# A change to a kernel

A Trainium2 kernel in raw Bass. Each change is traced through the code before it is run; then its result is given, and at the end why.

## The inputs

From the reference program:

~~~python
D_MODEL = 1024
BATCH = 1
SEQ = 256
DEPTH = 2
NORM_EPS = 1e-6
CONV_WIDTH = 4
DN_HEADS = 4
DN_HEAD_DIM = 128
DN_WIDTH = DN_HEADS * DN_HEAD_DIM
DN_CHUNK = 64
MB_HEADS = 4
MB_HEAD_DIM = 128
MB_WIDTH = MB_HEADS * MB_HEAD_DIM
MB_BLOCK = 256
MB_TOP_K = 3
MB_QUERY_BLOCK = 16
MB_SCALE = MB_HEAD_DIM ** -0.5
ROPE_THETA = 500000.0
ROPE_DIMS = MB_HEAD_DIM // 4
LRU_WIDTH = 512
LRU_GROUPS = 8
LRU_GROUP_DIM = LRU_WIDTH // LRU_GROUPS
LRU_C = 8.0
N_BRANCH = 3
FFN_HIDDEN = -(-8 * D_MODEL // (3 * 256)) * 256
IN_SPLIT_WIDTHS = (DN_WIDTH, DN_WIDTH, DN_WIDTH, DN_WIDTH, DN_HEADS, DN_HEADS,
                   MB_WIDTH, MB_WIDTH, MB_WIDTH, LRU_WIDTH, LRU_WIDTH, N_BRANCH * D_MODEL)
IN_COLS = sum(IN_SPLIT_WIDTHS)
kernel_name = 'hybrid_deltanet_moba_rglru_block'
~~~

The reference program's inputs, by name, type and shape:

~~~text
x: float32 [1, 256, 1024]
norm_mix: float32 [2, 1024]
w_in: float32 [2, 1024, 7688]
b_gate: float32 [2, 3072]
dn_conv: float32 [2, 4, 1536]
dn_a_log: float32 [2, 4]
dn_dt_bias: float32 [2, 4]
dn_norm: float32 [2, 128]
dn_out: float32 [2, 512, 1024]
mb_out: float32 [2, 512, 1024]
lru_conv_w: float32 [2, 4, 512]
lru_conv_b: float32 [2, 512]
lru_w_r: float32 [2, 8, 64, 64]
lru_b_r: float32 [2, 512]
lru_w_i: float32 [2, 8, 64, 64]
lru_b_i: float32 [2, 512]
lru_lambda: float32 [2, 512]
lru_out: float32 [2, 512, 1024]
w_o: float32 [2, 1024, 1024]
norm_ffn: float32 [2, 1024]
ffn_in: float32 [2, 1024, 5632]
ffn_down: float32 [2, 2816, 1024]
norm_final: float32 [1024]
~~~

## The kernel

This version passes the check below. Parts that the changes do not touch are left out, as marked.

~~~python
from contextlib import ExitStack
import numpy as np
import concourse.bass as bass
from concourse import mybir
F32 = mybir.dt.float32
F32R = mybir.dt.float32r
I32 = mybir.dt.int32
ALU = mybir.AluOpType
ACT = mybir.ActivationFunctionType
AX = mybir.AxisListType.X
P = 128
D = 1024
T = 256
L = 2
HEADS = 4
HD = 128
SUB = 64
TAPS = 4
EPS = 1e-6
FFN = 2816
KT = D // P
HALF = 1024
C_IN = 30
C_Y = 6
C_WO = 4
PAIRS = FFN // 256
C_FFN = 3 * PAIRS
CH = C_IN + C_Y + C_WO + C_FFN
NH = 2 * CH
FFN0 = C_IN + C_Y + C_WO
RING = 5
AHEAD = RING - 1
ROOT = -27.0 / 1024
MV0 = 26
CONVS, LX = (2, 3, 0, 1, 4, 5), (12, 13)
AT = {2: 4, 6: 6, 3: 8, 7: 10, 0: 12, 8: 14, 1: 16, 9: 18, 4: 20, 14: 22, 5: 24, 12: 30, 13: 32, 15: 34}
GATE0 = 36
FM = sorted(AT, key=AT.get)
CHUNK = {AT[c] // 2: c for c in FM}
TQ, TK, TV, TMQ, TMK, TMV, TLX, TLY, TZ, TG = 0, 4, 8, 12, 16, 20, 24, 28, 32, 36
NT = 60
OFF = {}
def _place(names):
    at = 0
    for name, n in names:
        OFF[name] = at
        at += n
    return at
NPAR = _place([("conv", 16 * TAPS), ("convb", 4), ("br", 4), ("bi", 4), ("lam", 4),
               ("dnorm", 1), ("alog", 4), ("dtb", 4), ("wr", 512), ("wi", 512)])
CON = {}
# ... lines 52 to 56 left out
NCON = _at
class Signal:
    def __init__(self, sem, name, known):
        self.sem, self.name = sem, name
        self.marks = known.get(name, {})
        self.n, self.new, self.layer = 0, {}, -1
    def up(self, step=None, layer=None):
        self.n += 1
        if step is not None:
            self.mark(step, layer)
        return self.sem, 1
    def mark(self, step, layer=None):
        self.new[self.layer if layer is None else layer, step] = self.n
    def at(self, layer, step):
        return self.sem, self.marks.get((layer, step), 1)
    def last(self, back=0):
        return self.sem, self.n - back
def build(nc, wstream, params, gbias, consts, norms, final, x_in, ident_in, ab_in, mixture, turned, probs, out, known):
    ctx = ExitStack()
    with ctx:
        def sb(name, shape, dt=F32):
            return ctx.enter_context(nc.sbuf_tensor(name, shape, dt))
        def sem(name):
            return ctx.enter_context(nc.semaphore(name))
# ... lines 81 to 87 left out
        bhi = sb("bhi", [P, 12, T], F32R)
        blo = sb("blo", [P, 12, T], F32R)
        con = sb("con", [P, NCON])
        ident = sb("ident", [P, P])
        par = sb("par", [P, NPAR])
        nrm = sb("nrm", [P, 2 * L * KT])
        tmp = sb("tmp", [P, 2, 2 * T])
        tmq = sb("tmq", [P, 2 * T])
        Tm = sb("Tm", [P, 8, SUB])
        Rm = sb("Rm", [P, 8, SUB])
        Rs = sb("Rs", [P, 4, SUB])
        inv = sb("inv", [P, 8, P])
        attnT = sb("attnT", [P, 8, P])
        Vb = sb("Vb", [P, 8, HD])
        Kend = sb("Kend", [P, HEADS, HD])
        small = sb("small", [P, 308])
        wab = sb("wab", [P, KT, 16], F32R)
        rab = sb("rab", [P, L, KT, 8])
        bank = [ctx.enter_context(nc.psum_tensor(f"bank{i}", [P, 512], F32)) for i in range(8)]
        loaded_raw = [sem(f"loaded_raw{i}") for i in range(RING)]
        loaded_x = [sem(f"loaded_x{i}") for i in range(2)]
        loaded_final, loaded_ident = sem("loaded_final"), sem("loaded_ident")
        loaded_gb = [sem(f"loaded_gb{i}") for i in range(2)]
        loaded_con, loaded_nrm, loaded_par, loaded_ab = (sem(n) for n in ("loaded_con", "loaded_nrm", "loaded_par", "loaded_ab"))
        stored = sem("stored")
        written_mix, loaded_mix = sem("written_mix"), sem("loaded_mix")
        written_hid, loaded_hid = sem("written_hid"), sem("loaded_hid")
        written_probs, loaded_probs = sem("written_probs"), sem("loaded_probs")
        PE = Signal(sem("tensor_done"), "pe", known)
        DV = Signal(sem("vector_done"), "dv", known)
        AC = Signal(sem("scalar_done"), "ac", known)
        PO = Signal(sem("gpsimd_done"), "po", known)
        signals = (PE, DV, AC, PO)
        block = ctx.enter_context(nc.Block())
        def c_(name, n=None, p=slice(0, P)):
            return con[p, CON[name]:CON[name] + n]
        def p_(name, i=0, n=1, p=slice(0, P)):
            return par[p, OFF[name] + i:OFF[name] + i + n]
        sm = {}
        at = 0
        for name, n in [("gcol", 8), ("bcol", 8), ("egc", 8), ("gneg", 8), ("mx", 8), ("rs", 8),
                        ("brh", 4), ("bih", 4), ("sp2", 4), ("sp4n", 4), ("nwh", 1), ("anex", 4), ("hr", 2), ("s2r", 2),
                        ("s4", 4), ("wn", 2), ("un", 2), ("v", 12), ("vabs", 12), ("e", 12), ("s", 12), ("s2", 12), ("acc", 12),
                        ("g", 8), ("ss", 2), ("nr", 2), ("ssk", 8), ("ssq", 8), ("sso", 8), ("kw", 8), ("kb", 8), ("kr", 8),
                        ("vsc", 8), ("qe", 8), ("ro", 8), ("n0", 16), ("n1", 16)]:
            sm[name] = small[:, at:at + n]
            at += n
        assert at <= 308
        def tiles(t, n, p=slice(0, P)):
            return proj[p, t:t + n, :]
        def flat(ap):
            return ap.rearrange("p a b -> p (a b)")
        def mat(t):
            return flat(tiles(t, 2)).rearrange("p (g c) -> p g c", g=8)
        def wide(t, n):
            return flat(tiles(t, n)).rearrange("p (g c) -> p g c", c=P)
        def over(ap, n):
            return ap.unsqueeze(1).broadcast_to([ap.shape[0], n, ap.shape[1]])
        def each(ap, n):
            return ap.unsqueeze(2).broadcast_to([ap.shape[0], ap.shape[1], n])
        ROT, AB, E1, NC, N01, CM, XM = 48, 44, 36, 40, 42, 44, 46
        SQJ, XS = 52, 36
        PR, PT, VTOK = 48, 54, 8
# ... lines 151 to 153 left out
        MIX, GB = 0, (16, 18)
        JUNK, FINAL, XW = 44, TZ, 8
# ... lines 156 to 159 left out
        def b3(i, g):
            return bank[i][:, :].rearrange("p (g c) -> p g c", g=g)
        def ffn_half(f):
            if f < 4:
                return "gu", 0, f
            j, r = divmod(f - 4, 6)
            if j == PAIRS - 1:
                return "dn", j, r
            return ("gu", j + 1, r) if r < 4 else ("dn", j, r - 4)
        def ffn_done(j):
            return 6 * j + 2 if j else 4
        def ffn_turned(j):
            return 6 * j + 6 if j < PAIRS - 1 else 6 * j + 3
        TH, HID = 0, 4
        LASTF = 6 * (PAIRS - 1) - 2
        LASTK = 2 * FFN0 + LASTF
        CONV_AT = tuple(AT[c] + 2 for c in CONVS)
        NM = L * NH
        def raw_of(m):
            return raw[:, m % RING, :]
        def whi_of(m):
            return whi[:, m % RING, :]
        def wlo_of(m):
            return wlo[:, m % RING, :]
        def y_bank(i):
            return 2 * (i % 2)
        def gate_bank(e, t):
            return bank[6 * (e % 2) + t]
        def gate_tiles(e, t):
            return flat(tiles(TG + 4 * e + 2 * t, 2))
        def mix_tiles(t, hf):
            return flat(tiles(MIX + 4 * t + 2 * hf, 2))
        def mix_turned(hf, i):
            return bank[i][:, :] if hf else flat(tiles(MIXT + 2 * i, 2))
        def gu_bank(j, t):
            return bank[(2 * j - 2 + t) % 3 if j else 4 + t]
        def in_bank(c):
            return bank[FM.index(c) % 2]
        def in_copied(c):
            if c in CONVS:
                return DV, ("conv", CONVS.index(c))
            if c in LX:
                return DV, ("xc", LX.index(c))
            return AC, ("in", c)
        def by_transfer(j):
            return 1 <= j < PAIRS - 1
        def hid_turned(j):
            return flat(tiles(HID + 2 * (j % 2), 2)) if by_transfer(j) else bank[3][:, :]
        def hid_count(l, j):
            return l * (PAIRS - 2) + j
        def xt_of(kt, t):
            return bank[6 + kt // 4][:, (kt % 4) * P:(kt % 4 + 1) * P] if t else bank[kt // 2][:, (kt % 2) * P:(kt % 2 + 1) * P]
        def landed(m):
            return loaded_raw[m % RING], 16 * (m // RING + 1)
        @block.sync
        def _(sp):
            def load(m):
                if m >= RING:
                    sp.wait_ge(*DV.at("w", ("lo", m - RING)))
                sp.dma_start(raw_of(m), wstream[m // 2, :, (m % 2) * HALF:(m % 2 + 1) * HALF]).then_inc(loaded_raw[m % RING], 16)
# ... lines 220 to 231 left out
            for l in range(L):
# ... lines 233 to 235 left out
                for k in range(NH):
# ... lines 237 to 261 left out
                                             flat(tiles(MIX32 + 2 * t, 2, slice(32 * a, 32 * a + 32))).rearrange("c (b r) -> c b r", r=32)).then_inc(written_mix, 16)
                        sp.wait_ge(written_mix, 128 * (l + 1))
                        sp.dma_start(tiles(MIXT, 4), mixture.rearrange("(f b) c t -> (b c) f t", f=4)).then_inc(loaded_mix, 16)
                    if l * NH + k + RING < NM:
                        load(l * NH + k + RING)
                    for e in range(6):
                        if k == (GATE0 + 5, GATE0 + 2)[e] if e < 2 else k == GATE0 + 4 * e + 1:
                            sp.wait_ge(*(DV.at(l, ("gate", e - 2, 1)) if e > 1 else PE.at(l, "o0" if e else ("vn", 1))))
                            sp.dma_start(flat(tiles(GB[e % 2], 2)), gbias[l, e]).then_inc(loaded_gb[e % 2], 16)
                    if l == L - 1 and k == 2 * FFN0:
                        sp.wait_ge(*DV.at(l, ("mixed", 3)))
                        sp.dma_start(flat(tiles(FINAL, 4)), final).then_inc(loaded_final, 16)
            for t, c in ((0, 0), (0, 1), (1, 0), (1, 1)):
                sp.wait_ge(*(DV.at(L, ("out", t)) if c else AC.at(L, ("out", t))))
                sp.dma_start(out[:, t, c * 512:(c + 1) * 512], x[:, t, c * 512:(c + 1) * 512]).then_inc(stored, 16)
            sp.wait_ge(stored, 64)
        @block.tensor
        def _(pe):
            def products(dst, wcol, m, hi, lo, first, last):
                pe.matmul(dst, whi_of(m)[:, wcol], hi, start=first, stop=False, skip_group_check=True)
                pe.matmul(dst, whi_of(m)[:, wcol], lo, start=False, stop=False, skip_group_check=True)
                return pe.matmul(dst, wlo_of(m)[:, wcol], hi, start=False, stop=last, skip_group_check=True)
            def wait_split(l, k):
                pe.wait_ge(*DV.at("w", ("lo", l * NH + k)))
            def cols(j):
                return slice(j * P, (j + 1) * P)
            def by_output(l, k, dst, start_kt):
                for i in range(4):
                    kt = start_kt + i
                    for n in range(2):
                        ins = products(dst[:, n * T:(n + 1) * T], cols(2 * i + n), l * NH + k,
                                       ahi[:, kt, :], alo[:, kt, :], kt == 0 and n == 0, kt == KT - 1)
                ins.then_inc(*PE.up(("bulk", k)))
            def y_half(l, k, base):
                br, m = (k // 2 - C_IN) % 3, l * NH + k
                for t in range(2):
                    tok = slice(t * P, (t + 1) * P)
                    for i in range(2):
                        kt, col = (k % 2) * 2 + i, slice(i * 512, (i + 1) * 512)
                        dst, hi, lo = bank[base + t][:, :], bhi[:, 4 * br + kt, tok], blo[:, 4 * br + kt, tok]
                        pe.matmul(dst, hi, whi_of(m)[:, col], start=kt == 0, stop=False, skip_group_check=True)
                        pe.matmul(dst, hi, wlo_of(m)[:, col], start=False, stop=False, skip_group_check=True)
                        ins = pe.matmul(dst, lo, whi_of(m)[:, col], start=False, stop=kt == 3, skip_group_check=True)
                ins.then_inc(*PE.up(("bulk", k)))
            def by_tokens(l, k, hi, lo, first):
                m = l * NH + k
                for t in range(2):
                    tok = slice(t * P, (t + 1) * P)
                    for c in range(2):
                        dst, col = bank[4 + 2 * t + c][:, :], slice(c * 512, (c + 1) * 512)
                        pe.matmul(dst, hi[:, tok], whi_of(m)[:, col], start=first, stop=False, skip_group_check=True)
                        pe.matmul(dst, hi[:, tok], wlo_of(m)[:, col], start=False, stop=False, skip_group_check=True)
                        ins = pe.matmul(dst, lo[:, tok], whi_of(m)[:, col], start=False, stop=False, skip_group_check=True)
                ins.then_inc(*PE.up(("bulk", k)))
            def by_tokens_last(l, k, hi, lo, between):
                for t in range(2):
                    tok = slice(t * P, (t + 1) * P)
                    for h in range(2):
                        m = l * NH + k - 1 + h
                        for c in range(2):
# ... lines 322 to 325 left out
                            if h:
                                ins.then_inc(*PE.up(("acc", k, t, c)))
                        if t == 1 and h == 0:
                            ins.then_inc(*PE.up(("bulk", k - 1)))
# ... lines 330 to 372 left out
            def turn_hidden(l, j):
                for t in range(2):
                    pe.wait_ge(*DV.at(l, ("hid", j, t)))
                    for f in range(2):
                        ins = pe.transpose(bank[3][:, f * T + t * P:f * T + (t + 1) * P],
                                           proj[:, HID + 2 * (j % 2) + t, f * P:(f + 1) * P], ident[:, :])
                ins.then_inc(*PE.up(("hT", j)))
            def turn_last(l, t):
                pe.wait_ge(*DV.at(l, ("hid", PAIRS - 1, t)))
                for f in range(2):
                    ins = pe.transpose(bank[2 + t][:, f * P:(f + 1) * P],
                                       proj[:, HID + 2 * ((PAIRS - 1) % 2) + t, f * P:(f + 1) * P], ident[:, :])
                ins.then_inc(*PE.up(("hT", PAIRS - 1, t)))
            def down_half(l, k, j, q, t):
                m, b, tok = l * NH + k, 2 * (j % 2) + q, slice(t * P, (t + 1) * P)
                for c in range(2):
                    dst, col = bank[4 + 2 * t + c][:, :], slice(c * 512, (c + 1) * 512)
                    pe.matmul(dst, bhi[:, b, tok], whi_of(m)[:, col], start=False, stop=False, skip_group_check=True)
                    pe.matmul(dst, bhi[:, b, tok], wlo_of(m)[:, col], start=False, stop=False, skip_group_check=True)
                    ins = pe.matmul(dst, blo[:, b, tok], whi_of(m)[:, col], start=False, stop=k == NH - 1, skip_group_check=True)
                    if k == NH - 1:
                        ins.then_inc(*PE.up(("acc", k, t, c)))
                return ins
            def last_group(l):
                j = PAIRS - 1
                for t in range(2):
                    i = 2 * j - 2 + t
                    pe.wait_ge(*DV.at(l, ("hid", 1 + (i - 3) // 2, (i - 3) % 2)))
                    for q in range(4):
                        if t == 0:
                            wait_split(l, LASTK + q)
                        ins = token_half(l, LASTK + q, q, t, gu_bank(j, t)[:, :])
                        if q == 3:
                            ins.then_inc(*PE.up(("gu", j, t)))
                        elif t == 1:
                            ins.then_inc(*PE.up(("bulk", LASTK + q)))
                PE.mark(("bulk", LASTK + 3))
                turn_last(l, 0)
                pe.wait_ge(*DV.at(l, ("hidden", j - 1)))
                for q in range(2):
                    wait_split(l, LASTK + 4 + q)
                    down_half(l, LASTK + 4 + q, j - 1, q, 0)
                turn_last(l, 1)
                pe.wait_ge(*DV.at(l, ("hidden", j, 0)))
                for q in range(2):
                    wait_split(l, LASTK + 6 + q)
                    down_half(l, LASTK + 6 + q, j, q, 0)
                for q in range(2):
                    down_half(l, LASTK + 4 + q, j - 1, q, 1).then_inc(*PE.up(("bulk", LASTK + 4 + q)))
                pe.wait_ge(*DV.at(l, ("hidden", j, 1)))
                down_half(l, LASTK + 6, j, 0, 1).then_inc(*PE.up(("bulk", LASTK + 6)))
                if l + 1 < L:
                    PE.layer = l + 1
                    x_transpose(l + 1, "mix", 0)
                    PE.layer = l
                down_half(l, LASTK + 7, j, 1, 1)
                PE.mark(("bulk", LASTK + 7))
            def x_transpose(l, step, t):
                for c in range(2):
                    if step == "ffn":
                        pe.wait_ge(*DV.at(l, ("ffn", "x", t, c)))
                    elif c == 0:
                        pe.wait_ge(*AC.at(l, ("xs", t)))
# ... lines 436 to 443 left out
            def token_half(l, k, q, t, dst):
                m, tok = l * NH + k, slice(t * P, (t + 1) * P)
                for n in range(2):
                    kt, col = 2 * q + n, slice(n * 512, (n + 1) * 512)
                    if k < 4:
                        pe.wait_ge(*DV.at(l, ("mix", "lo", t, kt)))
                    pe.matmul(dst, ahi[:, kt, tok], whi_of(m)[:, col], start=kt == 0, stop=False, skip_group_check=True)
                    pe.matmul(dst, ahi[:, kt, tok], wlo_of(m)[:, col], start=False, stop=False, skip_group_check=True)
                    ins = pe.matmul(dst, alo[:, kt, tok], whi_of(m)[:, col], start=False, stop=kt == KT - 1, skip_group_check=True)
                return ins
            def z_in_turns(l):
                for q, t in ((0, 0), (1, 0), (0, 1), (1, 1), (2, 0), (2, 1), (3, 0), (3, 1)):
                    if t == 0:
                        wait_split(l, q)
                    ins = token_half(l, q, q, t, bank[4 + t][:, :])
                    if q == 3:
                        ins.then_inc(*PE.up(("z", t)))
                    elif t == 1:
                        ins.then_inc(*PE.up(("bulk", q)))
                    if (q, t) == (0, 0):
                        x_transpose(l, "mix", 1)
                PE.mark(("bulk", 3))
# ... lines 466 to 478 left out
            def mv_tokens(l, k):
                q = k - MV0
                for t in range(2):
                    if q == 0 and t == 0:
                        pe.wait_ge(*DV.at(l, "attn"))
                    ins = token_half(l, k, q, t, bank[6 + t][:, :])
                    if q == 3:
                        ins.then_inc(*PE.up(("mv", t)))
                if q < 3:
                    ins.then_inc(*PE.up(("bulk", k)))
                else:
                    PE.mark(("bulk", k))
# ... lines 491 to 507 left out
            def turn_mixed(l, hf):
                for t in range(2):
                    pe.wait_ge(*DV.at(l, ("mixf", hf, t)))
                    for f in range(4):
                        ins = pe.transpose(mix_turned(hf, f // 2)[:, (f % 2) * T + t * P:(f % 2) * T + (t + 1) * P],
                                           mix_tiles(t, hf)[:, f * P:(f + 1) * P], ident[:, :])
                ins.then_inc(*PE.up(("mixT", hf)))
            def exact(dst, lhsT, rhs, start=True, stop=True):
                return pe.matmul(dst, lhsT, rhs, start=start, stop=stop, skip_group_check=True)
            def turn(b, j, src):
                return pe.transpose(b3(b + j // 4, 4)[:, j % 4, :], src, ident[:, :])
# ... lines 519 to 754 left out
        def _(act):
            def hi(m):
                act.wait_ge(*landed(m))
                if m >= RING:
                    act.wait_ge(*PE.at((m - RING) // NH, ("bulk", (m - RING) % NH)))
                act.copy(whi_of(m), raw_of(m)).then_inc(*AC.up(("hi", m), "w"))
            def square(l, t, c):
                act.activation(flat(tiles(JUNK + 4 * t + 2 * c, 2)), x[:, t, c * 512:(c + 1) * 512], ACT.Square,
                               accum_out=sm["s4"][:, 2 * t + c:2 * t + c + 1]).then_inc(*AC.up(("sq4", t, c)))
            def x_round(l, step, nidx, t, kts):
                tok = slice(t * P, (t + 1) * P)
                for kt in kts:
                    if kt % 2 == 0:
                        act.wait_ge(*PE.at(l, (step, "xT", t, kt // 4 * 2 + 1 if t else kt // 2)))
                    act.activation(ahi[:, kt, tok], xt_of(kt, t), ACT.Copy,
                                   scale=nrm[:, nidx * KT + kt:nidx * KT + kt + 1]).then_inc(*AC.up((step, "hi", t, kt // 2)))
            def x_scaled(l, t):
                act.wait_ge(*DV.at(l, ("mix", "nr", t)))
                act.activation(flat(tiles(XS + 4 * t, 2)), x[:, t, 0:512], ACT.Copy, scale=sm["nr"][:, t:t + 1]).then_inc(*AC.up(("xs", t)))
            def mix_norm_first(l):
                def squares_of(t):
                    act.wait_ge(loaded_x[t], 16)
                    square(l, t, 0)
                    square(l, t, 1)
# ... lines 779 to 805 left out
            def ffn_norm(l):
                for t in range(2):
                    x_round(l, "ffn", 2 * l + 1, t, range(KT))
                for t in range(2):
                    squares("ffn", t)
            def wab_hi(l):
                if l == 0:
                    act.wait_ge(loaded_ab, 16)
                act.copy(wab[:, :, 0:8], rab[:, l, :, :]).then_inc(*AC.up("wabh"))
            def squares(step, t):
                act.activation(flat(tiles(JUNK + 4 * t, 4)), x[:, t, :], ACT.Square,
                               accum_out=sm["ss"][:, t:t + 1]).then_inc(*AC.up((step, "sq", t)))
# ... lines 818 to 835 left out
            def side(l, k):
# ... lines 837 to 928 left out
                if k in (41, 46):
# ... lines 930 to 934 left out
                    for t in range(2, 4):
                        for a, pa in halves:
                            act.activation(proj[pa, dst + t, :], bank[3][other[a], (t - 2) * T:(t - 1) * T], ACT.Tanh,
                                           bias=sm[bias][pa, t:t + 1], scale=0.5).then_inc(*AC.up())
                    AC.mark("tanh_i" if k == 41 else "tanh_r")
                if k == 39:
                    for m in range(2):
                        if m:
                            act.wait_ge(*DV.at(l, "o1"))
                        for h in range(HEADS):
                            act.activation(wide(OJ, 4)[:, 4 * m + h, :], wide(O1, 2)[:, h, :] if m else b3(4, 4)[:, h, :], ACT.Square,
                                           accum_out=sm["sso"][:, 2 * h + m:2 * h + m + 1]).then_inc(*AC.up())
                    AC.mark("osq")
                if k == 47:
                    act.wait_ge(*AC.last())
                    for t in range(4):
                        act.activation(proj[:, A0 + t, :], proj[:, TR + t, :], ACT.Exp,
                                       bias=sm["sp4n"][:, t:t + 1], scale=sm["sp4n"][:, t:t + 1]).then_inc(*AC.up())
                if k == 48:
                    act.wait_ge(*AC.last())
                    for t in range(4):
                        act.activation(proj[:, TR + t, :], proj[:, TR + t, :], ACT.Tanh,
                                       bias=sm["sp2"][:, t:t + 1], scale=sm["sp2"][:, t:t + 1]).then_inc(*AC.up())
                    AC.mark("a0")
                if k == 44:
                    act.wait_ge(*PE.at(l, "oT"))
                    for i in range(2):
                        act.activation(flat(bhi[:, 2 * i:2 * i + 2, :]), bank[4 + i][:, :], ACT.Copy, scale=sm["nwh"]).then_inc(*AC.up(("dnhi", i)))
                if k == 51:
                    act.wait_ge(*DV.at(l, "lru_m"))
                    act.activation(tiles(TR, 4), tiles(TR, 4), ACT.Sqrt).then_inc(*AC.up("sqT"))
                if k == 54:
                    act.wait_ge(*DV.at(l, "lru_uv"))
                    act.activation(tiles(TI, 4), tiles(TLY, 4), ACT.Square).then_inc(*AC.up("y2"))
                if k == 56:
                    act.wait_ge(*DV.at(l, "gelu_in"))
                    act.activation(tiles(TI, 4), tiles(TI, 4), ACT.Tanh, scale=float(np.sqrt(2 / np.pi))).then_inc(*AC.up("gelu_t"))
                if k == 59:
                    act.wait_ge(*DV.at(l, "lru_f"))
                    act.activation(bhi[:, 8:12, :], tiles(TI, 4), ACT.Copy, scale=0.25).then_inc(*AC.up("lruhi"))
                if k > GATE0 + 4 and (k - GATE0) % 4 == 1 and (k - GATE0 - 5) // 4 < 6:
                    e = (k - GATE0 - 5) // 4
                    act.wait_ge(*DV.at(l, ("gate", e, 1)))
                    act.activation(tiles(TG + 4 * e, 4), tiles(TG + 4 * e, 4), ACT.Tanh, scale=0.5).then_inc(*AC.up(("gate", e)))
                if k in (70, 74):
                    hf = int(k == 74)
# ... lines 981 to 984 left out
                    for i in range(2):
                        q = 2 * hf + i
                        act.activation(flat(ahi[:, 2 * q:2 * q + 2, :]), mix_turned(hf, i), ACT.Copy, scale=0.5).then_inc(*AC.up(("mixhi", q)))
                if k == 2 * FFN0:
                    ffn_norm(l)
                for j in range(PAIRS):
                    if k == 2 * FFN0 + ffn_done(j):
                        if j == 0:
                            act.wait_ge(*DV.at(l, "scales"))
                        for t in range(2):
                            act.wait_ge(*PE.at(l, ("gu", j, t)))
                            act.activation(proj[:, TH + 2 * (j % 2) + t, :], gu_bank(j, t)[:, 0:256], ACT.Tanh,
                                           scale=sm["hr"][:, t:t + 1]).then_inc(*AC.up(("ftanh", j, t)))
                    if k == 2 * FFN0 + ffn_turned(j):
                        if by_transfer(j):
                            act.wait_ge(loaded_hid, 16 * hid_count(l, j))
                        else:
                            act.wait_ge(*PE.at(l, ("hT", j)))
                        act.copy(flat(bhi[:, 2 * (j % 2):2 * (j % 2) + 2, :]), hid_turned(j)).then_inc(*AC.up(("hidhi", j)))
            def last_group(l):
                j, first = PAIRS - 1, l * NH + LASTK + 4
                def tanh(t):
                    act.wait_ge(*PE.at(l, ("gu", j, t)))
                    act.activation(proj[:, TH + 2 * (j % 2) + t, :], gu_bank(j, t)[:, 0:256], ACT.Tanh,
                                   scale=sm["hr"][:, t:t + 1]).then_inc(*AC.up(("ftanh", j, t)))
                def hidhi(t):
                    act.wait_ge(*PE.at(l, ("hT", j, t)))
                    act.copy(bhi[:, 2 * (j % 2):2 * (j % 2) + 2, t * P:(t + 1) * P],
                             bank[2 + t][:, 0:2 * P].rearrange("p (f c) -> p f c", f=2)).then_inc(*AC.up(("hidhi", j, t)))
                hi(first)
                tanh(0)
                act.wait_ge(loaded_hid, 16 * hid_count(l, j - 1))
                act.copy(flat(bhi[:, 2 * ((j - 1) % 2):2 * ((j - 1) % 2) + 2, :]), hid_turned(j - 1)).then_inc(*AC.up(("hidhi", j - 1)))
                for i in (1, 2, 3):
                    hi(first + i)
                tanh(1)
                hidhi(0)
                if l + 1 < L:
                    hi(first + 4)
                hidhi(1)
# ... lines 1025 to 1030 left out
                    mix_norm(l)
                else:
                    mix_norm_first(l)
                for k in range(LASTK):
                    if k == 2 * FFN0:
                        side(l, k)
                    taps(l, k)
                    hi(l * NH + k + AHEAD)
                    if k != 2 * FFN0:
                        side(l, k)
                last_group(l)
            AC.layer = L
            for t in range(2):
                for c in range(2):
                    act.wait_ge(*DV.at(L, ("mix", "x", t, c)))
                    square(L, t, c)
                act.wait_ge(*DV.at(L, ("mix", "nr", t)))
                act.wait_ge(*DV.at(L, ("xw", t)))
                act.activation(x[:, t, 0:512], flat(tiles(XW + 2 * t, 2)), ACT.Copy,
                               scale=sm["nr"][:, t:t + 1]).then_inc(*AC.up(("out", t)))
        @block.vector
        def _(dv):
            def step(ins, name=None):
                ins.then_inc(*DV.up(name))
                return DV.n
            def settle(back=0):
                dv.wait_ge(*DV.last(back))
            def lo(m):
                dv.wait_ge(*AC.at("w", ("hi", m)))
                dv.tensor_tensor(wlo_of(m), raw_of(m), whi_of(m), ALU.subtract).then_inc(*DV.up(("lo", m), "w"))
            def rsqrt(l, src, y, n, scale, eps, done):
                w, u = sm["n0"][:, 0:n], sm["n1"][:, 0:n]
                step(dv.tensor_scalar(w if len(src.shape) == 2 else w.rearrange("p (t m) -> p t m", m=2), src, scale, eps, ALU.mult, ALU.add))
                settle()
                step(dv.tensor_scalar(y.bitcast(I32), w.bitcast(I32), -0.5, float(0x5F3759DF), ALU.mult, ALU.add))
                for i, (a, b) in enumerate((((3.0 / 8.0) ** 0.5, 15.0 / 8.0), (-0.5, 1.5))):
                    settle()
                    step(dv.scalar_tensor_tensor(out=u, in0=y, scalar=a, in1=y, op0=ALU.mult, op1=ALU.mult))
                    settle()
                    step(dv.tensor_tensor(u, u, w, ALU.mult))
                    if i == 0:
                        settle()
                        step(dv.scalar_tensor_tensor(out=u, in0=u, scalar=-1.25 / a, in1=u, op0=ALU.add, op1=ALU.mult))
                    settle()
                    step(dv.scalar_tensor_tensor(out=y, in0=u, scalar=b, in1=y, op0=ALU.add, op1=ALU.mult), done if i else None)
            def wab_lo(l):
                dv.wait_ge(*AC.at(l, "wabh"))
                step(dv.tensor_tensor(wab[:, :, 8:16], rab[:, l, :, :], wab[:, :, 0:8], ALU.subtract), "wab")
            def log1p(l, e, s, s2, acc):
                step(dv.tensor_scalar(s2, e, 2.0, None, ALU.add))
                settle()
# ... lines 1082 to 1097 left out
            def conv(l, srcs, dsts, ws, done):
                for s in (1, 2, 3):
                    for i in range(2):
                        if s > 1:
                            settle(1)
                        step(dv.scalar_tensor_tensor(out=dsts[i][:, s:T], in0=srcs[i][:, 0:T - s], scalar=par[:, ws[i] + 3 - s:ws[i] + 4 - s],
                                                     in1=dsts[i][:, s:T], op0=ALU.mult, op1=ALU.add), done)
            def x_add(l, step_name, k, t, c):
                dv.wait_ge(*PE.at(l - 1 if step_name == "mix" else l, ("acc", k, t, c)))
                cols = slice(c * 512, (c + 1) * 512)
                step(dv.tensor_tensor(x[:, t, cols], bank[4 + 2 * t + c][:, :], x[:, t, cols], ALU.add), (step_name, "x", t, c))
            def x_split(l, name, nidx, t, kts):
                tok = slice(t * P, (t + 1) * P)
                for kt in kts:
                    if kt % 2 == 0:
                        dv.wait_ge(*AC.at(l, (name, "hi", t, kt // 4 * 2 + 1 if t else kt // 2)))
                    step(dv.scalar_tensor_tensor(out=alo[:, kt, tok], in0=xt_of(kt, t), scalar=nrm[:, nidx * KT + kt:nidx * KT + kt + 1],
                                                 in1=ahi[:, kt, tok].bitcast(F32), op0=ALU.mult, op1=ALU.subtract), (name, "lo", t, kt))
            def ffn_update(l):
                x_add(l, "ffn", 2 * FFN0 - 1, 0, 0)
                x_add(l, "ffn", 2 * FFN0 - 1, 0, 1)
                x_split(l, "ffn", 2 * l + 1, 0, (0, 1))
                x_add(l, "ffn", 2 * FFN0 - 1, 1, 0)
                x_add(l, "ffn", 2 * FFN0 - 1, 1, 1)
                x_split(l, "ffn", 2 * l + 1, 0, range(2, KT))
                x_split(l, "ffn", 2 * l + 1, 1, range(KT))
            def root(l, t, order=(0, 1)):
                y, w, u = (sm[n][:, t:t + 1] for n in ("nr", "wn", "un"))
                a, b = (sm["s4"][:, 2 * t + c:2 * t + c + 1] for c in order)
                dv.wait_ge(*AC.at(l, ("sq4", t, order[0])))
                step(dv.tensor_scalar(u, a, 1.0 / D, EPS, ALU.mult, ALU.add))
                settle()
                dv.wait_ge(*AC.at(l, ("sq4", t, order[1])))
                step(dv.scalar_tensor_tensor(out=w, in0=b, scalar=1.0 / D, in1=u, op0=ALU.mult, op1=ALU.add))
                settle()
                step(dv.tensor_scalar(y.bitcast(I32), w.bitcast(I32), -0.5, float(0x5F3759DF), ALU.mult, ALU.add))
                settle()
                step(dv.scalar_tensor_tensor(out=u, in0=y, scalar=w, in1=y, op0=ALU.mult, op1=ALU.mult))
                settle()
                step(dv.scalar_tensor_tensor(out=u, in0=u, scalar=-10.0 / 3.0, in1=u, op0=ALU.add, op1=ALU.mult))
                settle()
                step(dv.scalar_tensor_tensor(out=y, in0=u, scalar=5.0, in1=y, op0=ALU.add, op1=ALU.mult))
                settle()
                step(dv.scalar_tensor_tensor(out=u, in0=y, scalar=w, in1=y, op0=ALU.mult, op1=ALU.mult))
                settle()
                step(dv.scalar_tensor_tensor(out=y, in0=u, scalar=-64.0 / 3.0, in1=y, op0=ALU.add, op1=ALU.mult), ("mix", "nr", t))
            def x_scaled(l, t):
                dv.wait_ge(*DV.at(l, ("mix", "nr", t)))
                step(dv.tensor_scalar(flat(tiles(XS + 4 * t + 2, 2)), x[:, t, 512:D], sm["nr"][:, t:t + 1], None, ALU.mult), ("xs", t))
            def mix_update_first(l):
                def split(t, *kts):
                    x_split(l, "mix", 0, t, kts)
# ... lines 1150 to 1164 left out
                def split(t, *kts):
                    x_split(l, "mix", 2 * l, t, kts)
# ... lines 1167 to 1176 left out
                lo(l * NH + 2)
                root(l, 1)
                x_scaled(l, 1)
                lo(l * NH + 3)
                split(1, *range(KT))
            def last_update():
                def weigh(t):
                    step(dv.tensor_tensor(flat(tiles(XW + 2 * t, 2)), x[:, t, 0:512], flat(tiles(FINAL, 4))[:, 0:512], ALU.mult), ("xw", t))
                def weighed(t):
                    dv.wait_ge(*DV.at(L, ("mix", "nr", t)))
                    step(dv.scalar_tensor_tensor(out=x[:, t, 512:D], in0=x[:, t, 512:D], scalar=sm["nr"][:, t:t + 1],
                                                 in1=flat(tiles(FINAL, 4))[:, 512:D], op0=ALU.mult, op1=ALU.mult), ("out", t))
                dv.wait_ge(loaded_final, 16)
                step(dv.tensor_scalar(tiles(FINAL, 4), tiles(FINAL, 4), ROOT, None, ALU.mult), "final")
                for t in range(2):
                    x_add(L, "mix", NH - 1, t, 0)
                    x_add(L, "mix", NH - 1, t, 1)
                    settle(1)
                    weigh(t)
                    root(L, t)
                    weighed(t)
            def rnorm(l, name):
                dv.wait_ge(*AC.at(l, (name, "sq", 1)))
                rsqrt(l, sm["ss"], sm["nr"], 2, 1.0 / D, EPS, (name, "nr"))
            def side(l, k):
                if k == 0:
                    wab_lo(l)
                if k == 5:
                    dv.wait_ge(loaded_par, l * 16 + 16)
                    step(dv.tensor_scalar(sm["v"][:, 0:4], p_("lam", 0, 4), -1.0, None, ALU.mult))
                    step(dv.tensor_scalar(sm["brh"], p_("br", 0, 4), 0.5, None, ALU.mult))
                    step(dv.tensor_scalar(sm["bih"], p_("bi", 0, 4), 0.5, None, ALU.mult))
                    step(dv.tensor_scalar(sm["nwh"], p_("dnorm"), 0.5, None, ALU.mult))
# ... lines 1210 to 1229 left out
                    step(dv.scalar_tensor_tensor(out=sm["acc"], in0=sm["v"], scalar=0.0, in1=sm["acc"], op0=ALU.max, op1=ALU.add))
# ... lines 1231 to 1254 left out
                if k == 15:
                    dv.wait_ge(*AC.at(l, "ssk"))
                    step(dv.tensor_scalar(sm["kw"], sm["ssk"], 4 * EPS, None, ALU.add))
                    settle()
                    step(dv.reciprocal(sm["kb"], sm["kw"]))
                    settle()
                    step(dv.tensor_tensor(sm["kb"], sm["kb"], sm["bcol"], ALU.mult), "kb")
# ... lines 1262 to 1334 left out
                    step(dv.scalar_tensor_tensor(out=sm["sso"], in0=sm["sso"], scalar=1.0 / HD, in1=sm["qe"], op0=ALU.mult, op1=ALU.add))
# ... lines 1336 to 1488 left out
                        step(dv.tensor_tensor(flat(blo[:, b, :]), hid_turned(j), flat(bhi[:, b, :]).bitcast(F32), ALU.subtract), ("hidden", j))
            HSM = UU
            def last_group(l):
                j, first = PAIRS - 1, l * NH + LASTK + 4
                def hid(t):
                    th = proj[:, TH + 2 * (j % 2) + t, :]
                    dv.wait_ge(*AC.at(l, ("ftanh", j, t)))
                    step(dv.scalar_tensor_tensor(out=th, in0=th, scalar=1.0, in1=gu_bank(j, t)[:, 0:256], op0=ALU.add, op1=ALU.mult))
                    settle()
                    step(dv.scalar_tensor_tensor(out=proj[:, HID + 2 * (j % 2) + t, :], in0=th, scalar=sm["s2r"][:, t:t + 1],
                                                 in1=gu_bank(j, t)[:, 256:512], op0=ALU.mult, op1=ALU.mult), ("hid", j, t))
                def hidden(t):
                    b, tok = slice(2 * (j % 2), 2 * (j % 2) + 2), slice(t * P, (t + 1) * P)
                    dv.wait_ge(*AC.at(l, ("hidhi", j, t)))
                    step(dv.tensor_tensor(blo[:, b, tok], bank[2 + t][:, 0:2 * P].rearrange("p (f c) -> p f c", f=2),
                                          bhi[:, b, tok].bitcast(F32), ALU.subtract), ("hidden", j, t))
                lo(first)
                hid(0)
                b = slice(2 * ((j - 1) % 2), 2 * ((j - 1) % 2) + 2)
                dv.wait_ge(*AC.at(l, ("hidhi", j - 1)))
                step(dv.tensor_tensor(flat(blo[:, b, :]), hid_turned(j - 1), flat(bhi[:, b, :]).bitcast(F32), ALU.subtract), ("hidden", j - 1))
                for i in (1, 2, 3):
                    lo(first + i)
                hid(1)
                hidden(0)
                if l + 1 < L:
                    lo(first + 4)
                hidden(1)
# ... lines 1517 to 1543 left out
        def _(po):
            for l in range(L):
                PO.layer = l
                po.wait_ge(*AC.at(l, "dif"))
                po.affine_select(wide(E1, 4), wide(E1, 4), [[0, 8], [1, P]], ALU.is_ge, -1e4, base=0, channel_multiplier=-1).then_inc(*PO.up("causal"))
        return {s.name: s.new for s in signals}
def _columns(w):
    return np.concatenate([w[:, :, 0:1536], w[:, :, 2056:4616], w[:, :, 1536:2048], w[:, :, 4616:]], axis=2)
def _constants():
    con = np.zeros((P, NCON), np.float32)
    def put(name, a):
        con[:a.shape[0], CON[name]:CON[name] + a.shape[1]] = a
    q = np.arange(P)
    put("causal", np.where(q[None, :] <= q[:, None], 0.0, -1e30).astype(np.float32))
    put("fold", np.tile(np.eye(8, dtype=np.float32), (2, 1)))
# ... lines 1559 to 1562 left out
    put("cos", np.tile(np.concatenate([cos, cos], 0), (4, 1)))
    put("sin", np.tile(np.concatenate([-sin, sin], 0), (4, 1)))
# ... lines 1565 to 1568 left out
    def level(r, c, s):
        return ((r // (2 * s) == c // (2 * s)) & (r % (2 * s) >= s) & (c % (2 * s) < s)).astype(np.float32)
# ... lines 1571 to 1573 left out
def kernel(x, norm_mix, w_in, b_gate, dn_conv, dn_a_log, dn_dt_bias, dn_norm, dn_out, mb_out,
# ... lines 1575 to 1578 left out
    A = np.asarray
# ... lines 1580 to 1607 left out
    def put(name, a):
        par[:, :a.shape[1], OFF[name]:OFF[name] + a.shape[2]] = a
    def tiled(a, n):
        return A(a).reshape(L, n, P).transpose(0, 2, 1)
# ... lines 1612 to 1636 left out
    for _ in range(3):
        nc = bacc.Bacc("TRN2", target_bir_lowering=False, num_devices=1)
        args = [nc.dram_tensor(n, a.shape, mybir.dt.from_np(a.dtype), kind="ExternalInput").ap() for n, a in arrays.items()]
        args.append(nc.dram_tensor("mixture_dram", (16, 32, T), F32, kind="Internal").ap())
        args.append(nc.dram_tensor("turned_dram", (2, 8, 32, T), F32, kind="Internal").ap())
        args.append(nc.dram_tensor("probs_dram", (4, 32, 12 * P), F32, kind="Internal").ap())
        o = nc.dram_tensor("out_dram", (P, 2, D), F32, kind="ExternalOutput").ap()
# ... lines 1644 to 1648 left out
~~~

## The check

Each version is built for the chip and then run in the instruction-level simulator with its race detector on. The run must end, and the outputs must be finite and agree with the reference within bounds. A version can fail by a data race, a semaphore race, a deadlock, NaN or inf, wrong values, a read of memory that it has not written, or a refusal by the build. The simulator fills memory that was never written with NaN and refuses most reads of bytes that still belong to an earlier tile. The race detector takes semaphore waits and drains, with what follows from them, as order. Queue order serves between TensorE's matmuls and transposes, except in the row-tile case below; on another engine it does not order a compute instruction's write after an earlier compute instruction's read, whatever the distance. It also counts as data races, when nothing orders them, two engines on one PSUM bank and 32-partition quadrant, reads included; two matmuls from different row tiles of one tiling mode into one bank and quadrant; and two Pool instructions in which different Q7 cores both read or both write the same 16 partitions, the cores being counted from each operand's start partition. A wait on an engine's compute instruction covers its earlier compute instructions. Most reads of SBUF or PSUM bytes last written under another tensor's name are refused, padding included.

## Change 1, to the kernel above

~~~diff
--- before.py
+++ after.py
@@ -100,7 +100,7 @@
         attnT = sb("attnT", [P, 8, P])
         Vb = sb("Vb", [P, 8, HD])
         Kend = sb("Kend", [P, HEADS, HD])
-        small = sb("small", [P, 308])
+        small = sb("small", [P, 312])
         wab = sb("wab", [P, KT, 16], F32R)
         rab = sb("rab", [P, L, KT, 8])
         bank = [ctx.enter_context(nc.psum_tensor(f"bank{i}", [P, 512], F32)) for i in range(8)]
@@ -128,11 +128,11 @@
         for name, n in [("gcol", 8), ("bcol", 8), ("egc", 8), ("gneg", 8), ("mx", 8), ("rs", 8),
                         ("brh", 4), ("bih", 4), ("sp2", 4), ("sp4n", 4), ("nwh", 1), ("anex", 4), ("hr", 2), ("s2r", 2),
                         ("s4", 4), ("wn", 2), ("un", 2), ("v", 12), ("vabs", 12), ("e", 12), ("s", 12), ("s2", 12), ("acc", 12),
-                        ("g", 8), ("ss", 2), ("nr", 2), ("ssk", 8), ("ssq", 8), ("sso", 8), ("kw", 8), ("kb", 8), ("kr", 8),
+                        ("g", 8), ("ss", 2), ("nr", 2), ("ssk", 8), ("ssq", 8), ("sso", 8), ("kw", 8), ("kb", 8), ("kr", 8), ("sq", 3), ("rt", 1),
                         ("vsc", 8), ("qe", 8), ("ro", 8), ("n0", 16), ("n1", 16)]:
             sm[name] = small[:, at:at + n]
             at += n
-        assert at <= 308
+        assert at <= 312
         def tiles(t, n, p=slice(0, P)):
             return proj[p, t:t + n, :]
         def flat(ap):
@@ -173,6 +173,9 @@
         TH, HID = 0, 4
         LASTF = 6 * (PAIRS - 1) - 2
         LASTK = 2 * FFN0 + LASTF
+        OUT1 = 384
+        MEAN = (2 * ROOT) ** 2 / D
+        PIECES = ((0, 512), (512, 256), (768, 256))
         CONV_AT = tuple(AT[c] + 2 for c in CONVS)
         NM = L * NH
         def raw_of(m):
@@ -271,10 +274,12 @@
                     if l == L - 1 and k == 2 * FFN0:
                         sp.wait_ge(*DV.at(l, ("mixed", 3)))
                         sp.dma_start(flat(tiles(FINAL, 4)), final).then_inc(loaded_final, 16)
-            for t, c in ((0, 0), (0, 1), (1, 0), (1, 1)):
-                sp.wait_ge(*(DV.at(L, ("out", t)) if c else AC.at(L, ("out", t))))
-                sp.dma_start(out[:, t, c * 512:(c + 1) * 512], x[:, t, c * 512:(c + 1) * 512]).then_inc(stored, 16)
-            sp.wait_ge(stored, 64)
+            sp.wait_ge(*AC.at(L, ("out", 0)))
+            sp.wait_ge(*DV.at(L, ("out", 0)))
+            sp.dma_start(out[:, 0, :], x[:, 0, :]).then_inc(stored, 16)
+            sp.wait_ge(*DV.at(L, ("out", 1)))
+            sp.dma_start(out[:, 1, OUT1:D], x[:, 1, OUT1:D]).then_inc(stored, 16)
+            sp.wait_ge(stored, 48)
         @block.tensor
         def _(pe):
             def products(dst, wcol, m, hi, lo, first, last):
@@ -393,6 +398,17 @@
                     if k == NH - 1:
                         ins.then_inc(*PE.up(("acc", k, t, c)))
                 return ins
+            def down_out(l):
+                j, tok = PAIRS - 1, slice(P, 2 * P)
+                for i, at, n, qs in ((0, 0, 512, (0, 1)), (1, 512, 512, (0,)), (1, 512, 256, (1,)), (2, 768, 256, (1,))):
+                    for q in qs:
+                        m, b, col = l * NH + LASTK + 6 + q, 2 * (j % 2) + q, slice(at, at + n)
+                        dst = bank[6 + at // 512][:, at % 512:at % 512 + n]
+                        pe.matmul(dst, bhi[:, b, tok], whi_of(m)[:, col], start=False, stop=False, skip_group_check=True)
+                        pe.matmul(dst, bhi[:, b, tok], wlo_of(m)[:, col], start=False, stop=False, skip_group_check=True)
+                        ins = pe.matmul(dst, blo[:, b, tok], whi_of(m)[:, col], start=False, stop=q == 1, skip_group_check=True)
+                    if q:
+                        ins.then_inc(*PE.up(("acc", NH - 1, 1, i)))
             def last_group(l):
                 j = PAIRS - 1
                 for t in range(2):
@@ -420,6 +436,9 @@
                 for q in range(2):
                     down_half(l, LASTK + 4 + q, j - 1, q, 1).then_inc(*PE.up(("bulk", LASTK + 4 + q)))
                 pe.wait_ge(*DV.at(l, ("hidden", j, 1)))
+                if l == L - 1:
+                    down_out(l)
+                    return
                 down_half(l, LASTK + 6, j, 0, 1).then_inc(*PE.up(("bulk", LASTK + 6)))
                 if l + 1 < L:
                     PE.layer = l + 1
@@ -1040,14 +1059,25 @@
                         side(l, k)
                 last_group(l)
             AC.layer = L
-            for t in range(2):
-                for c in range(2):
-                    act.wait_ge(*DV.at(L, ("mix", "x", t, c)))
-                    square(L, t, c)
-                act.wait_ge(*DV.at(L, ("mix", "nr", t)))
-                act.wait_ge(*DV.at(L, ("xw", t)))
-                act.activation(x[:, t, 0:512], flat(tiles(XW + 2 * t, 2)), ACT.Copy,
-                               scale=sm["nr"][:, t:t + 1]).then_inc(*AC.up(("out", t)))
+            for c in range(2):
+                act.wait_ge(*DV.at(L, ("mix", "x", 0, c)))
+                square(L, 0, c)
+            act.wait_ge(*AC.at(L, ("sq4", 0, 0)))
+            act.activation(sm["rt"], sm["s4"][:, 0:1], ACT.Sqrt).then_inc(*AC.up())
+            act.wait_ge(*DV.at(L, ("mix", "nr", 0)))
+            act.wait_ge(*DV.at(L, ("xw", 0)))
+            act.activation(x[:, 0, 0:512], flat(tiles(XW, 2)), ACT.Copy, scale=sm["nr"][:, 0:1]).then_inc(*AC.up(("out", 0)))
+            for i, (at, n) in enumerate(PIECES):
+                act.wait_ge(*DV.at(L, ("mix", "x", 1, i)))
+                act.activation(flat(tiles(JUNK + 4, 4))[:, at:at + n], x[:, 1, at:at + n], ACT.Square,
+                               accum_out=sm["sq"][:, i:i + 1]).then_inc(*AC.up(("sq1", i)))
+            act.wait_ge(*AC.at(L, ("sq1", 2)))
+            act.wait_ge(*DV.at(L, "mean"))
+            act.activation(sm["rt"], sm["sq"][:, 2:3], ACT.Sqrt, bias=sm["un"][:, 1:2], scale=MEAN).then_inc(*AC.up("root"))
+            act.wait_ge(*DV.at(L, ("mix", "nr", 1)))
+            act.activation(x[:, 1, 0:OUT1], flat(tiles(XW + 4, 4))[:, 0:OUT1], ACT.Copy, scale=sm["nr"][:, 1:2]).then_inc(*AC.up(("out", 1)))
+            act.wait_ge(*AC.at(L, ("out", 1)))
+            act.dma_start(out[:, 1, 0:OUT1], x[:, 1, 0:OUT1]).then_inc(stored, 16)
         @block.vector
         def _(dv):
             def step(ins, name=None):
@@ -1186,15 +1216,45 @@
                     dv.wait_ge(*DV.at(L, ("mix", "nr", t)))
                     step(dv.scalar_tensor_tensor(out=x[:, t, 512:D], in0=x[:, t, 512:D], scalar=sm["nr"][:, t:t + 1],
                                                  in1=flat(tiles(FINAL, 4))[:, 512:D], op0=ALU.mult, op1=ALU.mult), ("out", t))
+                fin = flat(tiles(FINAL, 4))
+                y, w, u, r = sm["nr"][:, 1:2], sm["wn"][:, 1:2], sm["un"][:, 1:2], sm["n0"][:, 0:1]
+                def x_piece(i):
+                    at, n = PIECES[i]
+                    dv.wait_ge(*PE.at(L - 1, ("acc", NH - 1, 1, i)))
+                    step(dv.tensor_tensor(x[:, 1, at:at + n], bank[6 + at // 512][:, at % 512:at % 512 + n], x[:, 1, at:at + n], ALU.add), ("mix", "x", 1, i))
+                def weigh_piece(i):
+                    at, n = PIECES[i]
+                    dv.wait_ge(*DV.at(L, ("mix", "x", 1, i)))
+                    step(dv.tensor_tensor(flat(tiles(XW + 4, 4))[:, at:at + n], x[:, 1, at:at + n], fin[:, at:at + n], ALU.mult), ("xw", i + 1))
                 dv.wait_ge(loaded_final, 16)
                 step(dv.tensor_scalar(tiles(FINAL, 4), tiles(FINAL, 4), ROOT, None, ALU.mult), "final")
-                for t in range(2):
-                    x_add(L, "mix", NH - 1, t, 0)
-                    x_add(L, "mix", NH - 1, t, 1)
-                    settle(1)
-                    weigh(t)
-                    root(L, t)
-                    weighed(t)
+                x_add(L, "mix", NH - 1, 0, 0)
+                x_add(L, "mix", NH - 1, 0, 1)
+                settle(1)
+                weigh(0)
+                root(L, 0)
+                weighed(0)
+                x_piece(0)
+                weigh_piece(0)
+                dv.wait_ge(*AC.at(L, ("sq1", 0)))
+                step(dv.tensor_scalar(u, sm["sq"][:, 0:1], MEAN, EPS * D * MEAN, ALU.mult, ALU.add))
+                x_piece(1)
+                x_piece(2)
+                dv.wait_ge(*AC.at(L, ("sq1", 1)))
+                step(dv.scalar_tensor_tensor(out=u, in0=sm["sq"][:, 1:2], scalar=MEAN, in1=u, op0=ALU.mult, op1=ALU.add), "mean")
+                weigh_piece(1)
+                dv.wait_ge(*AC.at(L, ("sq1", 2)))
+                dv.wait_ge(*DV.at(L, "mean"))
+                step(dv.scalar_tensor_tensor(out=w, in0=sm["sq"][:, 2:3], scalar=MEAN, in1=u, op0=ALU.mult, op1=ALU.add))
+                weigh_piece(2)
+                dv.wait_ge(*AC.at(L, "root"))
+                step(dv.reciprocal(y, sm["rt"]))
+                settle()
+                step(dv.scalar_tensor_tensor(out=r, in0=y, scalar=w, in1=y, op0=ALU.mult, op1=ALU.mult))
+                settle()
+                step(dv.scalar_tensor_tensor(out=y, in0=r, scalar=-3.0, in1=y, op0=ALU.add, op1=ALU.mult), ("mix", "nr", 1))
+                settle()
+                step(dv.tensor_scalar(x[:, 1, OUT1:D], flat(tiles(XW + 4, 4))[:, OUT1:D], y, None, ALU.mult), ("out", 1))
             def rnorm(l, name):
                 dv.wait_ge(*AC.at(l, (name, "sq", 1)))
                 rsqrt(l, sm["ss"], sm["nr"], 2, 1.0 / D, EPS, (name, "nr"))
~~~

### Trace

1. Hunks in order.
   - `small` grows from 308 to 312 columns, and `sq` (3) and `rt` (1) join the name list.
   - `OUT1 = 384`, `MEAN` and `PIECES = ((0,512),(512,256),(768,256))` are added.
   - SP tail: one store of `x[:, 0, :]`, one of `x[:, 1, 384:1024]`, and a final wait on `stored` of 48.
   - PE: new `down_out(l)` on banks 6 and 7, called from `last_group` when `l == L - 1`, followed by `return`.
   - ACT tail: token half 0 as before plus a `Sqrt` into `rt`. Half 1 gets three squares into `sq`, a `Sqrt` with pointer bias, a scaled copy and a DMA issued from ACT.
   - DVE `last_update`: half 0 as before; half 1 in pieces with a new root, using `wn`, `un`, `n0` and tiles 12 to 15.

2. Space in `small`. The listed widths run to 77 after `s4`, 153 after `acc`, 213 after `kr`, 217 with `sq` and `rt`, and 273 after `n1`. That lies under 312, and the growth is 16 bytes per partition. Closed.

3. Marks removed by the early return. Does anything need ("bulk", LASTK+6) or ("bulk", LASTK+7) in the last layer? FFN0 is 40, LASTK is 80 + 58 = 138, and NH is 73 × 2 = 146, so these are halves 144 and 145. `hi(m)` waits for half m − RING, which would need m = 290 + 5 in layer 1, past NM = 292. No such call exists. The ("acc", NH-1, 1, i) marks come from `if q: ins.then_inc(...)` for i = 0, 1, 2, and `x_piece` waits for these names at layer L − 1. Half 0 keeps its marks from `down_half(l, LASTK + 7, j, 0, 0)`, where k is 145. Closed.

4. `down_out` by hand, with j = 10, so b is 0 or 1 and tok is 128:256.
   - Tuple (0, 0, 512, (0,1)): six matmuls into bank 6, columns 0:512, and an increment for acc 0.
   - Tuple (1, 512, 512, (0,)): three matmuls into bank 7, columns 0:512, no increment.
   - Tuple (1, 512, 256, (1,)): three into bank 7, columns 0:256, and an increment for acc 1.
   - Tuple (2, 768, 256, (1,)): `bank[6 + 768 // 512]` is bank 7 again, columns 256:512, and an increment for acc 2.
   
   Each column gets q = 0 and q = 1 once, with `start=False`, so the sums are complete. Splits for halves 144 and 145 were waited for by `wait_split(l, LASTK + 6 + q)`, and `hidden` j, 1 is waited for before the call. The arithmetic is sound.

5. Who reads bank 7, and when? `x_piece(1)` has `dv.wait_ge(*PE.at(L - 1, ("acc", NH - 1, 1, 1)))` and then reads `bank[6 + 512 // 512][:, 0:256]`, on all 128 partitions. The acc 1 increment sits on the third tuple's last matmul. Three more matmuls follow it on PE, writing bank 7, columns 256:512, on the same partitions.

6. Does some other wait order those three before the DVE read? The lines before `x_piece(1)` on DVE are `x_piece(0)` (waits acc 0), `weigh_piece(0)` (waits DVE), and the wait for `("sq1", 0)`. ACT issues that square after `DV.at(L, ("mix", "x", 1, 0))`, so it carries nothing from PE later than acc 0. The acc 2 wait is in `x_piece(2)`, issued after `x_piece(1)`. In the other direction, `down_out` contains no `pe.wait_ge`. Neither the read nor the write is ordered before the other.

7. Do disjoint columns excuse it? The check names two engines on one PSUM bank and 32-partition quadrant, reads included. The Trainium skill's PSUM page says the same of the chip: a collision goes by bank and quadrant, even at disjoint columns, and the hardware does not hold either side back. Columns 0:256 and 256:512 of bank 7 share all four quadrants. PE will probably be finished by the time DVE has done two 512-wide operations and waited for a square, but that is timing, and the detector accepts only waits and drains as order.

8. Bank 6, by comparison: `x_piece(0)` follows acc 0, and later PE writes go to bank 7 only. `x_piece(2)` follows acc 2, the last matmul. Both are clean.

9. DVE statistics. `u` is written, then `x_piece(1)` and `x_piece(2)` run, then comes the wait for sq1 1. ACT issued that square after ("mix", "x", 1, 1), which is later than the write of `u`, so the in-place update reads settled data. `w` is written after a wait for "mean". The `settle()` after `dv.reciprocal(y, sm["rt"])` covers `w` before it is used as a scalar.

10. ACT. `Sqrt` waits for sq1 2 and for "mean", which cover `sq` and `un`. The first write of `rt`, from `s4`, precedes those squares on the same engine, and the sq1 2 wait covers it. The copy into `x[:, 1, 0:384]` waits for ("mix", "nr", 1), which comes after DVE's reads of x and writes of tiles 12 to 15. DVE's write of `x[:, 1, 384:1024]` comes after "root", hence after the squares that read it.

11. Values. `w` is 4·ROOT²·(mean + eps) and y is about 1/sqrt(w). Then r is about 1 and (r − 3)·y is −2y = −1/(|ROOT|·rms). FINAL is scaled by ROOT, which is negative, so the product is positive and normalised.

12. Stores. Two DMAs from SP and one from ACT give 48 on `stored`; each follows the writers of its slice, and ACT waits for its own ("out", 1) before its DMA. No count is missed.

13. Weighing. The build, the counts, the root and the stores hold. What remains is DVE's read in `x_piece(1)` of bank 7 against PE's piece 2 matmuls into the same bank, with no wait in either direction on any schedule. The forecast is that the race detector reports this PSUM bank conflict first.

Verdict before the run: it fails with a data race (chance of passing: 8 in 100).

### Result

The version failed with a data race.

~~~text
PsumBankConflict: PSUM bank conflict (core 0): DVE READ(bank7) and the earlier PE WRITE(bank7) both use PSUM bank 7, partitions 0-31, and nothing orders them: the earlier instruction is PE instruction #4913 and engine DVE is only synchronized with PE instructions through #4910.
Prior Instruction I-6433 :  PE Matmult out=[dt.float32@bank7_set+256:[[512, 128], [1, 256]]] in=[dt.float32r@whi_set+1792:[[5120, 128], [1, 256]], dt.float32r@blo_set+384:[[3072, 128], [1, 128]]] start_tensor_calc=False stop_tensor_calc=True tile_size=(128, 128) tile_position=(0, 0)  update:S[tensor_done]++1
Current Instruction I-10138 : DVE TensorTensor wait:S[tensor_done]>=447 out=[dt.float32@x_set+1536:[[2048, 128], [1, 256]]] in=[dt.float32@bank7_set:[[512, 128], [1, 256]], dt.float32@x_set+1536:[[2048, 128], [1, 256]]] op=AluOpType.add  update:S[vector_done]++1
~~~

## Trying a fix

Step 5 found it. Wait 447 is acc 1, covering PE through #4910; #4913 is the last of piece 2's three matmuls, writing bank7+256 while `x_piece(1)` reads bank7 columns 0:256. Both bank 7 pieces must wait for acc 2; bank 6 may keep acc 0.

~~~diff
--- before.py
+++ after.py
@@ -1221,5 +1221,5 @@
                 def x_piece(i):
                     at, n = PIECES[i]
-                    dv.wait_ge(*PE.at(L - 1, ("acc", NH - 1, 1, i)))
+                    dv.wait_ge(*PE.at(L - 1, ("acc", NH - 1, 1, 2 if i else 0)))
                     step(dv.tensor_tensor(x[:, 1, at:at + n], bank[6 + at // 512][:, at % 512:at % 512 + n], x[:, 1, at:at + n], ALU.add), ("mix", "x", 1, i))
                 def weigh_piece(i):
~~~

Acc 2 is on PE's last matmul, so both reads of bank 7 follow every write to it, while piece 0 still reads bank 6 early. `down_out` waits for nothing from DVE, so no cycle arises, and no count or space changes. The remaining risk is a fault hidden behind the first, perhaps tiles 12 to 15 against left-out lines or the new root; the traced order there looks sound. Chance of passing: 90 in 100.

The patched version passed the check.

The run confirms that waiting for acc 2 removes the conflict and that nothing behind it fails; the patched version was not run on a chip. It cures the fault and gives up the overlap of piece 1's add with piece 2's matmuls. "Both bank 7 pieces must wait for acc 2" is too strong: piece 2's products could go to a free bank and be added separately.

## Why change 1 failed

The rule comes from the check's text: two engines on one PSUM bank and 32-partition quadrant, reads included, need an order.

The earlier kernel was protected because each `x_add` read a whole bank after that bank's last matmul.

The Trainium skill's PSUM page measures collisions even at disjoint columns, with error 1004 and wrong data, so a run on a chip can go wrong whenever the two overlap; no run on a chip is shown here.

The trace in hindsight. The forecast was right, and steps 5 and 6 decided it.

Step 3 is false in one detail: "`down_half(l, LASTK + 7, j, 0, 0)`" should have q = 1, since the call is `down_half(l, LASTK + 6 + q, j, q, 0)`; k = 145 and the acc marks stand.

The other numbers recount: 273 columns, LASTK 138, NH 146, 48 on `stored`. The first result does not test steps 9 to 12, since the run stopped at the conflict; the patched version, which keeps those lines, passed.

To carry over. When an output is split into pieces with a signal each, look for a later matmul that writes the bank and a 32-partition quadrant that the consumer reads after an early piece's signal, even at other columns; a wait must order the two, in one direction or the other.
